# A change to a kernel

A Trainium2 kernel in Tile. Each change is traced through the code before it is run; then its result is given, and at the end why.

## The inputs

From the reference program:

~~~python
D_MODEL = 1024
BATCH = 1
SEQ = 1024
DEPTH = 1
CONV_WIDTH = D_MODEL // 2
RWKV_WIDTH = D_MODEL - CONV_WIDTH
RWKV_HEAD = 64
RWKV_HEADS = RWKV_WIDTH // RWKV_HEAD
CONV_K = 31
DECAY_LORA = 64
A_LORA = 64
GATE_LORA = 160
D_FF = 2816
FFN_CONV_K = 3
N_RWKV_IN = 3 * RWKV_WIDTH + DECAY_LORA + A_LORA + GATE_LORA
N_IN = 2 * CONV_WIDTH + N_RWKV_IN
RWKV_SPLITS = (RWKV_WIDTH, 2 * RWKV_WIDTH, 3 * RWKV_WIDTH,
               3 * RWKV_WIDTH + DECAY_LORA, 3 * RWKV_WIDTH + DECAY_LORA + A_LORA)
RMS_EPS = 1e-6
LN_EPS = 1e-5
LNX_EPS = 64e-5
kernel_name = 'hymba_conformer_rwkv7_convffn_adaln'
_drawn_inputs = setup_inputs
def setup_inputs(seed: int = 0) -> dict:
    key = jax.random.key(seed)
    ks = jax.random.split(key, 32)
    L = DEPTH
    nrm = lambda k, shape, s: jax.random.normal(k, shape, jnp.float32) * s
    return {
        'x': nrm(ks[0], (BATCH, SEQ, D_MODEL), 1.0),
        'c': nrm(ks[1], (BATCH, D_MODEL), 1.0),
        'ada_w': nrm(ks[2], (L, D_MODEL, 6 * D_MODEL), 0.5 * D_MODEL ** -0.5),
        'ada_b': nrm(ks[3], (L, 6 * D_MODEL), 0.02),
        'mix_pre_g': 1.0 + nrm(ks[4], (L, D_MODEL), 0.05),
        'mix_post_g': 1.0 + nrm(ks[5], (L, D_MODEL), 0.05),
        'w_in': nrm(ks[6], (L, D_MODEL, N_IN), D_MODEL ** -0.5),
        'conv_dw_w': nrm(ks[7], (L, CONV_K, CONV_WIDTH), CONV_K ** -0.5),
        'conv_dw_b': nrm(ks[8], (L, CONV_WIDTH), 0.02),
        'conv_ln_g': 1.0 + nrm(ks[9], (L, CONV_WIDTH), 0.05),
        'conv_ln_b': nrm(ks[10], (L, CONV_WIDTH), 0.02),
        'rwkv_mu': jax.random.uniform(ks[11], (L, N_RWKV_IN), jnp.float32),
        'w0': jax.random.uniform(ks[12], (L, RWKV_WIDTH), jnp.float32, minval=-5.0, maxval=1.0),
        'w2': nrm(ks[13], (L, DECAY_LORA, RWKV_WIDTH), 0.5 * DECAY_LORA ** -0.5),
        'a0': nrm(ks[14], (L, RWKV_WIDTH), 0.5),
        'a2': nrm(ks[15], (L, A_LORA, RWKV_WIDTH), 0.5 * A_LORA ** -0.5),
        'g2': nrm(ks[16], (L, GATE_LORA, RWKV_WIDTH), GATE_LORA ** -0.5),
        'k_k': 0.85 + nrm(ks[17], (L, RWKV_WIDTH), 0.05),
        'k_a': 1.0 + nrm(ks[18], (L, RWKV_WIDTH), 0.05),
        'r_k': nrm(ks[19], (L, RWKV_HEADS, RWKV_HEAD), 0.1),
        'lnx_g': 1.0 + nrm(ks[20], (L, RWKV_WIDTH), 0.05),
        'lnx_b': nrm(ks[21], (L, RWKV_WIDTH), 0.02),
        'w_out': nrm(ks[22], (L, D_MODEL, D_MODEL), D_MODEL ** -0.5),
        'ffn_pre_g': 1.0 + nrm(ks[23], (L, D_MODEL), 0.05),
        'ffn_post_g': 1.0 + nrm(ks[24], (L, D_MODEL), 0.05),
        'w_up': nrm(ks[25], (L, D_MODEL, 2 * D_FF), D_MODEL ** -0.5),
        'ffn_dw_w': nrm(ks[26], (L, FFN_CONV_K, 2 * D_FF), FFN_CONV_K ** -0.5),
        'ffn_dw_b': nrm(ks[27], (L, 2 * D_FF), 0.02),
        'w_down': nrm(ks[28], (L, D_FF, D_MODEL), D_FF ** -0.5),
    }
def setup_inputs(seed=0):
    import zlib
    import numpy as np
    out = dict(_drawn_inputs(seed))
    spreads = {}
    factors = {'mix_pre_g': 2.736,
     'mix_post_g': 3.394,
     'conv_dw_b': 7.297,
     'conv_ln_g': 15.844,
     'conv_ln_b': 38.348,
     'w2': 4.748,
     'k_k': 34.796,
     'k_a': 4.057,
     'lnx_g': 19.837,
     'lnx_b': 52.64,
     'ffn_pre_g': 2.963,
     'ffn_post_g': 4.189,
     'ffn_dw_b': 7.504}
    for name, (base, spread) in spreads.items():
        noise = np.random.default_rng([zlib.crc32(name.encode()), seed]).standard_normal(out[name].shape)
        drawn = base * np.exp(spread * noise) if base else spread * noise
        out[name] = __import__('jax').numpy.asarray(drawn.astype(out[name].dtype))
    for name, factor in factors.items():
        out[name] = (out[name] * factor).astype(out[name].dtype)
    return out
~~~

## The kernel

This version passes the check below. Lines that stand in the diff are not repeated here, as marked.

~~~python
import math
import numpy as np
import concourse.bass as bass
import concourse.tile as tile
from concourse import mybir
F32 = mybir.dt.float32
F32R = mybir.dt.float32r
AF = mybir.ActivationFunctionType
ALU = mybir.AluOpType
PSUM = bass.MemoryType.PSUM
DRAM = bass.MemoryType.DRAM
P = 128
D = 1024
T = 1024
HT = 512
NK = D // P
NC = HT // 64
CW = 512
NFF = 2816
NU = NFF // P
NM = 2 * NU
KC = 31
DEC = math.exp(-0.5)
_cols = {}
_n = 0
for _name, _k in (("c", 8), ("ada_b", 48), ("mix_pre_g", 8), ("mix_post_g", 8),
                  ("ffn_pre_g", 8), ("ffn_post_g", 8), ("conv_w", 4 * KC), ("conv_b", 4),
                  ("ln_g", 4), ("ln_b", 4), ("mu", 15), ("w0", 4), ("a0", 4), ("k_k", 4),
                  ("k_a", 4), ("r_k", 4), ("lnx_g", 4), ("lnx_b", 4), ("ffn_w", 3 * NM),
                  ("ffn_b", NM)):
    _cols[_name] = _n
    _n += _k
NPV = _n
_cc = {}
_m = 0
for _name, _k in (("ident", 128), ("bones", 128), ("cblk", 128), ("nmean", 128), ("m_mq", 64),
                  ("m_a", 64), ("m_off", 64), ("ones", 1), ("hind", 2), ("reset", 512)):
    _cc[_name] = _m
    _m += _k
NCC = _m
def constants():
    t = np.zeros((P, NCC), np.float32)
    i = np.arange(P)
    t[:, _cc["ident"]:_cc["ident"] + 128] = np.eye(P)
    blk = (i[:, None] // 64 == i[None, :] // 64).astype(np.float32)
    t[:, _cc["bones"]:_cc["bones"] + 128] = blk
    t[:, _cc["cblk"]:_cc["cblk"] + 128] = np.eye(P) - blk / 64
    t[:, _cc["nmean"]:_cc["nmean"] + 128] = -1.0 / CW
    s, u = i[:, None] % 64, np.arange(64)[None, :]
    t[:, _cc["m_mq"]:_cc["m_mq"] + 64] = u >= s
    t[:, _cc["m_a"]:_cc["m_a"] + 64] = u > s
    t[:, _cc["m_off"]:_cc["m_off"] + 64] = u // 16 > s // 16
    t[:, _cc["ones"]] = 1
    t[:64, _cc["hind"]] = 1
    t[64:, _cc["hind"] + 1] = 1
    t[:, _cc["reset"]:_cc["reset"] + 512] = (np.arange(512) % 64 != 0)
    return t
def build(nc, tc, I, O):
    V, S, G, TE = nc.vector, nc.scalar, nc.gpsimd, nc.tensor
    cp = tc.alloc_tile_pool(name="const", bufs=1)
    pv = cp.tile([P, NPV], F32, name="pv")
    nc.sync.dma_start(pv, I["pv"])
    cst = cp.tile([P, NCC], F32, name="cst")
    nc.scalar.dma_start(cst, I["cst"])
    w2a2 = cp.tile([P, 512], F32, name="w2a2")
    nc.scalar.dma_start(w2a2, I["w2a2"])
    g2t = cp.tile([P, 512], F32, name="g2t")
    nc.scalar.dma_start(g2t, I["g2a"])
    g2b = cp.tile([32, 512], F32, name="g2b")
    nc.scalar.dma_start(g2b, I["g2b"])
    def col(name, j=0, n=1):
        o = _cols[name] + j
        return pv[:, o:o + n]
    def cc(name, n):
        return cst[:, _cc[name]:_cc[name] + n]
    ident, bones, cblk, nmean = (cc(n, 128) for n in ("ident", "bones", "cblk", "nmean"))
    m_mq, m_a, m_off = (cc(n, 64) for n in ("m_mq", "m_a", "m_off"))
    ones, hind, reset = cc("ones", 1), cc("hind", 2), cc("reset", 512)
    eps = cp.tile([P, 4], F32, name="eps")
    for j, e in enumerate((1e-6, 1e-5, 64e-5, 0.0)):
        V.memset(eps[:, j:j + 1], e)
    EPS_RMS, EPS_LN, EPS_LNX, ZERO = (eps[:, j:j + 1] for j in range(4))
    om = cp.tile([P, 15], F32, name="om")
    V.tensor_scalar(om, col("mu", 0, 15), -1.0, 1.0, ALU.mult, ALU.add)
    oka = cp.tile([P, 4], F32, name="oka")
    V.tensor_scalar(oka, col("k_a", 0, 4), -1.0, 1.0, ALU.mult, ALU.add)
    sc = cp.tile([P, 8], F32, name="sc")
    S.activation(sc, col("c", 0, 8), AF.Silu, bias=ZERO)
    mod = cp.tile([P, 48], F32, name="mod")
    carry_q = cp.tile([P, 15], F32, name="carry_q")
    carry_u = cp.tile([P, 4, 30], F32, name="carry_u")
# ... lines 92 to 104 stand in the diff
        hi = wp.tile([P, n], F32R, name=f"wh_{name}", tag="wh")
        S.copy(hi, w)
        lo = wp.tile([P, n], F32R, name=f"wl_{name}", tag="wl")
        G.tensor_tensor(lo, w, hi.bitcast(F32), ALU.subtract)
        return hi, lo
    def split(hi, lo, src, hi_eng=None, lo_eng=None):
        if hi_eng is V:
            V.tensor_copy(hi, src)
        else:
            S.copy(hi, src)
        (lo_eng or V).tensor_tensor(lo, src, hi.bitcast(F32), ALU.subtract)
    def mm3(ps, w, x, first, last):
        (wh, wl), (xh, xl) = w, x
        TE.matmul(ps, wh, xh, start=first, stop=False)
# ... lines 119 to 156 stand in the diff
        for part in (1, 0):
            j = part * 8 + k
            w = wp.tile([P, 1024], F32, name=f"ada{j}", tag="w", bufs=2)
            nc.sync.dma_start(w, I["ada1"][2 * k + 1 - part])
            ps = bank(f"ada{j}")
            for kk in range(NK):
                TE.matmul(ps[:, 0:1], w[:, kk * P:(kk + 1) * P], sc[:, kk:kk + 1], start=kk == 0, stop=kk == NK - 1)
            V.tensor_tensor(mod[:, j:j + 1], ps[:, 0:1], col("ada_b", j), ALU.add)
            if part == 1:
                V.scalar_tensor_tensor(gm[:, k:k + 1], mod[:, j:j + 1], 1.0, col("mix_pre_g", k), ALU.add, ALU.mult)
    def modulate(x, rb, g, b, name):
        V.tensor_tensor(x, x, rb, ALU.mult)
        hh = hp.tile([P, HT], F32R, name=f"hh{name}", tag="hh")
        hl = hp.tile([P, HT], F32R, name=f"hl{name}", tag="hl")
        S.activation(hh, x, AF.Identity, scale=g, bias=b)
        G.tensor_scalar(x, x, g, b, ALU.mult, ALU.add)
        V.tensor_tensor(hl, x, hh.bitcast(F32), ALU.subtract)
        return hh, hl
# ... lines 175 to 183 stand in the diff
                else:
                    V.scalar_tensor_tensor(acc, w, sc[:, k:k + 1], acc, ALU.mult, ALU.add)
# ... lines 186 to 210 stand in the diff
            G.tensor_copy(q[:n, 0:1], carry_q[:n, j:j + 1])
        S.activation(q[:n, 1:], ps[:n], AF.Identity, scale=col("mu", j)[:n], bias=ZERO[:n])
        V.scalar_tensor_tensor(out, ps[:n], om[:n, j:j + 1], q[:n, 0:HT], ALU.mult, ALU.add)
        if half == 0:
            G.tensor_copy(carry_q[:n, j:j + 1], q[:n, HT:HT + 1])
# ... lines 216 to 224 stand in the diff
            G.tensor_copy(u[:, 0:30], carry_u[:, ct])
        V.tensor_tensor(u[:, 30:], pu, sg, ALU.mult)
        if half == 0:
# ... lines 228 to 239 stand in the diff
            V.tensor_scalar(acc, u[:, 0:HT], cw(0), col("conv_b", ct), ALU.mult, ALU.add)
            for k in range(1, KC):
# ... lines 242 to 261 stand in the diff
            nc.sync.dma_start(mixed[half][ct], accs[ct])
    def lora(h, half):
        la = rw.tile([P, HT], F32, name=f"la{half}", tag="la", bufs=1)
        shifted(in_tile(h, 8, f"la{half}"), half, 12, la)
        S.activation(la[:64], la[:64], AF.Tanh, bias=ZERO[:64])
        gd = rw.tile([P, HT], F32, name=f"gd{half}", tag="gd", bufs=1)
        shifted(in_tile(h, 9, f"gd{half}"), half, 13, gd)
        S.activation(gd, gd, AF.Sigmoid, bias=ZERO)
        ge = rw.tile([32, HT], F32, name=f"ge{half}", tag="ge", bufs=1)
        shifted(in_tile(h, 0, f"ge{half}", 32), half, 14, ge, 32)
        S.activation(ge, ge, AF.Sigmoid, bias=ZERO[:32])
        return la, gd, ge
    H0, H1 = slice(0, 64), slice(64, 128)
    def half_ops(f):
        f(H0, 0)
        f(H1, 1)
    def rwkv_pair(h, half, p, lo):
        la, gd, ge = lo
        n = f"{half}{p}"
        mt = lambda tag, bufs=1: rw.tile([P, HT], F32, name=f"{tag}{n}", tag=tag, bufs=bufs)
        k_ = mt("k")
        shifted(in_tile(h, 10 + 3 * p, f"k{n}"), half, 4 + p, k_)
        v_ = mt("v")
        shifted(in_tile(h, 11 + 3 * p, f"v{n}"), half, 8 + p, v_)
        r_ = mt("r")
        shifted(in_tile(h, 12 + 3 * p, f"r{n}"), half, p, r_)
        ps = bank(f"w{n}")
        TE.matmul(ps, w2a2[0:64, p * P:(p + 1) * P], la[0:64], start=True, stop=True)
        cs = mt("cs")
        S.activation(cs, ps, AF.Sigmoid, bias=col("w0", p))
        V.tensor_tensor_scan(cs, reset, cs, 0.0, ALU.mult, ALU.add)
        ep = rw.tile([P, NC, 65], F32, name=f"ep{n}", tag="ep", bufs=2)
        G.memset(ep[:, :, 0:1], 1.0)
        cs3 = cs.rearrange("p (c t) -> p c t", c=NC)
        S.activation(ep[:, :, 1:65], cs3, AF.Exp, scale=-DEC, bias=ZERO)
        einv = mt("einv")
        S.activation(einv, cs, AF.Exp, scale=DEC, bias=ZERO)
        e3, eprev = ep[:, :, 1:65], ep[:, :, 0:64]
        v3 = lambda t: t.rearrange("p (c t) -> p c t", c=NC)
        ps = bank(f"a{n}")
# ... lines 302 to 310 stand in the diff
        S.activation(m_, a_, AF.Identity, scale=col("k_a", p), bias=oka[:, p:p + 1])
        G.tensor_tensor(m_, m_, k_, ALU.mult)
        knew = m_
        rkp = wk.tile([P, NC, 3, 64], F32, name=f"rkp{n}", tag="rkp", bufs=2)
        bk = wk.tile([P, NC, 2, 64], F32, name=f"bk{n}", tag="bk", bufs=1)
        G.tensor_tensor(rkp[:, :, 0, :], v3(r_), e3, ALU.mult)
        half_ops(lambda r, hh: V.tensor_tensor(rkp[r, :, 1 + hh, :], v3(kkn)[r], eprev[r], ALU.mult))
        half_ops(lambda r, hh: V.tensor_tensor(bk[r, :, 1 - hh, :], v3(knew)[r], v3(einv)[r], ALU.mult))
        V.scalar_tensor_tensor(a_, a_, -1.0, kkn, ALU.mult, ALU.mult)
        half_ops(lambda r, hh: V.tensor_tensor(bk[r, :, hh, :], v3(a_)[r], v3(einv)[r], ALU.mult))
        V.scalar_tensor_tensor(r_, r_, col("r_k", p), knew, ALU.mult, ALU.mult)
        ps = bank(f"bo{n}")
        TE.matmul(ps, bones, r_, start=True, stop=True)
        bv = mt("bv", 2)
        V.tensor_tensor(bv, ps, v_, ALU.mult)
        at = wk.tile([P, NC, 64], F32, name=f"at{n}", tag="at", bufs=1)
        mq = wk.tile([P, NC, 2, 64], F32, name=f"mq{n}", tag="mq", bufs=2)
        bmask = lambda m, r, k: m[r].unsqueeze(1).broadcast_to([m[r].shape[0], k, 64])
# ... lines 329 to 369 stand in the diff
        pt = wk.tile([P, NC, 64], F32, name=f"ptl{n}", tag="pt", bufs=1)
# ... lines 371 to 377 stand in the diff
            nx = wk.tile([P, NC, 64], F32, name=f"wt{n}_{st}", tag="wt", bufs=3)
            V.tensor_tensor(nx, hb, dd[:, 1], ALU.add)
            cur = nx
# ... lines 381 to 393 stand in the diff
        for t_ in (zv, uv):
            S.copy(t_[H1, :, 0, :], vb[H1])
            S.copy(t_[H0, :, 1, :], vb[H0])
        if half == 0:
            V.memset(zv[H0, 0, 0, :], 0.0)
# ... lines 399 to 417 stand in the diff
            elif half == 0:
                V.scalar_tensor_tensor(carry_s[:, p], gps[:, 0:64], ep[:, c, 64:65], zp, ALU.mult, ALU.add)
            for r, hh in ((H0, 0), (H1, 1)):
# ... lines 421 to 431 stand in the diff
        TE.matmul(gb, g2t[:, p * P:(p + 1) * P], gd, start=True, stop=False)
        TE.matmul(gb, g2b[:, p * P:(p + 1) * P], ge, start=False, stop=True)
        V.scalar_tensor_tensor(ys, ys, col("lnx_b", p), gb, ALU.add, ALU.mult)
        nc.sync.dma_start(mixed[half][4 + p], ys)
    mixed = [[dr.tile([P, HT], F32, name=f"mx{half}_{k}") for k in range(8)] for half in range(2)]
    for half in range(2):
# ... lines 438 to 456 stand in the diff
    V.scalar_tensor_tensor(gf, mod[:, 32:40], 1.0, col("ffn_pre_g", 0, 8), ALU.add, ALU.mult)
    gpf = cp.tile([P, 8], F32, name="gpf")
    V.tensor_tensor(gpf, mod[:, 40:48], col("ffn_post_g", 0, 8), ALU.mult)
    x1d = [[dr.tile([P, HT], F32, name=f"x1{half}_{k}") for k in range(8)] for half in range(2)]
# ... lines 461 to 467 stand in the diff
            split(hh, hl, t)
            ins.append((hh, hl))
# ... lines 470 to 479 stand in the diff
    def residual(ms, half):
        rb = bcast(rstd(sumsq(ms, f"m{half}"), f"m{half}", ones, 1, 1.0 / D, EPS_RMS), f"m{half}", 1)
        for k in range(8):
            x = load_x(half, k, "xr")
            V.scalar_tensor_tensor(ms[k], ms[k], gpm[:, k:k + 1], rb, ALU.mult, ALU.mult)
            V.tensor_tensor(ms[k], ms[k], x, ALU.add)
# ... lines 486 to 492 stand in the diff
        rb = bcast(r, f"f{half}", 1)
        xs = ms if half == 0 else (load_x1(half, k, "xf") for k in range(8))
# ... lines 495 to 504 stand in the diff
            G.tensor_copy(z[:, 0:2], carry_z[:, m])
# ... lines 506 to 512 stand in the diff
        V.scalar_tensor_tensor(a, z[:, 0:HT], fw(0), a, ALU.mult, ALU.add)
        return a
    def up(h, half, fa):
        acts = []
        for j in range(NU):
            g_ = up_tile(h, half, j, fa)
            S.activation(g_, g_, AF.Silu, bias=ZERO)
            v_ = up_tile(h, half, NU + j, fa)
            V.tensor_tensor(g_, g_, v_, ALU.mult)
            ah = fa.tile([P, HT], F32R, name=f"ah{half}_{j}", tag="ah", bufs=NU)
            al = fa.tile([P, HT], F32R, name=f"al{half}_{j}", tag="al", bufs=NU)
            split(ah, al, g_)
# ... lines 525 to 551 stand in the diff
    fa = tc.alloc_tile_pool(name="fa", bufs=1, reuse_waits="tile")
    r0 = residual(m0, 0)
    m1 = out_proj(1)
    h = ffn_in(0, m0, r0)
    r1 = residual(m1, 1)
# ... lines 557 to 563 stand in the diff
def layout(inp):
    a = {k: np.asarray(v) for k, v in inp.items()}
    c = np.ascontiguousarray
    vec = lambda v: v.reshape(-1, P).T
    mu = a["rwkv_mu"][0]
    mu = np.concatenate([vec(mu[:1664 + 128]), np.pad(mu[1792:], (0, 96)).reshape(P, 1)], 1)
    taps = lambda w: w.reshape(w.shape[0], -1, P).transpose(2, 1, 0).reshape(P, -1)
    pv = np.concatenate([
        vec(a["c"][0]), vec(a["ada_b"][0]), vec(a["mix_pre_g"][0]), vec(a["mix_post_g"][0]),
        vec(a["ffn_pre_g"][0]), vec(a["ffn_post_g"][0]), taps(a["conv_dw_w"][0]),
        vec(a["conv_dw_b"][0]), vec(a["conv_ln_g"][0]), vec(a["conv_ln_b"][0]), mu,
        vec(a["w0"][0]), vec(a["a0"][0]), vec(a["k_k"][0]), vec(a["k_a"][0]),
        vec(a["r_k"][0].reshape(-1)), vec(a["lnx_g"][0]), vec(a["lnx_b"][0]),
        taps(a["ffn_dw_w"][0]), vec(a["ffn_dw_b"][0])], 1)
    mt = lambda w: w.reshape(w.shape[0] // P, P, -1, P).transpose(2, 1, 0, 3).reshape(-1, P, w.shape[0])
    w_in = a["w_in"][0]
    cols = []
    for t in range(4):
        cols += [t, 4 + t]
    cols += [20, 21]
    for p in range(4):
        cols += [12 + p, 16 + p, 8 + p]
    win = mt(w_in[:, :22 * P])[cols]
    winl = w_in[:, 22 * P:].reshape(8, P, 32).transpose(1, 0, 2).reshape(P, 256)
    ada = a["ada_w"][0]
    am = mt(ada[:, :2048])
    ada1 = am[[j for k in range(8) for j in (8 + k, k)]]
    ada2 = ada[:, 2048:].reshape(8, P, 4, 2, HT).transpose(2, 3, 0, 1, 4)
    return {
        "pv": c(pv), "cst": constants(),
        "w2a2": c(np.concatenate([a["w2"][0], a["a2"][0]], 0)),
        "g2a": c(a["g2"][0][:128]), "g2b": c(a["g2"][0][128:]),
# ... lines 596 to 602 stand in the diff
    from concourse.bass_utils import run_bass_kernel_spmd
    arrays = layout(inputs)
    nc = bacc.Bacc("TRN2", target_bir_lowering=False, num_devices=1)
    I = {n: nc.dram_tensor(n, a.shape, mybir.dt.from_np(a.dtype), kind="ExternalInput").ap() for n, a in arrays.items()}
    O = {"out": nc.dram_tensor("out", (2, 8, P, HT), F32, kind="ExternalOutput").ap()}
    with tile.TileContext(nc) as tc:
        build(nc, tc, I, O)
    r = run_bass_kernel_spmd(nc, [arrays], core_ids=[0])
    o = np.asarray(r.results[0]["out"])
    return np.ascontiguousarray(o.transpose(0, 3, 1, 2).reshape(1, T, D))
~~~

## The check

Each version is built for the chip and then run in the instruction-level simulator with its race detector on. The run must end, and the outputs must be finite and agree with the reference within bounds. A version can fail by a data race, a semaphore race, a deadlock, NaN or inf, wrong values, a read of memory that it has not written, or a refusal by the build. The simulator fills memory that was never written with NaN and refuses most reads of bytes that still belong to an earlier tile. Tile gives a tile its slot at its first write; tiles of one tag take their slots in the order in which the code first writes them, while other ready work may be reordered; a deadlock over slots is found when the kernel is built. The race detector takes semaphore waits and drains, with what follows from them, as order. Queue order serves between TensorE's matmuls and transposes, except in the row-tile case below; on another engine it does not order a compute instruction's write after an earlier compute instruction's read, whatever the distance. It also counts as data races, when nothing orders them, two engines on one PSUM bank and 32-partition quadrant, reads included; two matmuls from different row tiles of one tiling mode into one bank and quadrant; and two Pool instructions in which different Q7 cores both read or both write the same 16 partitions, the cores being counted from each operand's start partition. A wait on an engine's compute instruction covers its earlier compute instructions. Most reads of SBUF or PSUM bytes last written under another tensor's name are refused, padding included.

## Change 1, to the kernel above

~~~diff
--- before.py
+++ after.py
@@ -92,13 +92,12 @@
     carry_z = cp.tile([P, NM, 2], F32, name="carry_z")
     carry_s = cp.tile([P, 4, 64], F32, name="carry_s")
     ps_pool = tc.alloc_tile_pool(name="ps", bufs=8, space=PSUM)
-    def bank(name):
-        return ps_pool.tile([P, 512], F32, name=name, tag="b")
+    def bank(name, tag="s", bufs={"m": 3, "s": 2, "w": 1, "c": 1, "y": 1}):
+        return ps_pool.tile([P, 512], F32, name=name, tag=tag, bufs=bufs[tag])
     wp = tc.alloc_tile_pool(name="w", bufs=3)
     dr = tc.alloc_tile_pool(name="dr", bufs=1, space=DRAM)
-    gp = tc.alloc_tile_pool(name="g", bufs=18)
-    def slot(name, n=HT):
-        return gp.tile([P, n], F32, name=name, tag="g")
+    def slot(pool, tag, name, n=HT, bufs=1):
+        return pool.tile([P, n], F32, name=f"{tag}_{name}", tag=tag, bufs=bufs)
     def weight(src, name, n=1024):
         w = wp.tile([P, n], F32, name=f"w_{name}", tag="w", bufs=2)
         nc.sync.dma_start(w, src)
@@ -119,38 +118,40 @@
         TE.matmul(ps, wh, xl, start=False, stop=False)
         TE.matmul(ps, wl, xh, start=False, stop=last)
     hp = tc.alloc_tile_pool(name="hp", bufs=8)
-    def load_x(half, k, name="x"):
-        t = slot(f"{name}{half}_{k}")
+    xp = tc.alloc_tile_pool(name="xp", bufs=1)
+    def load_x(half, k, name="x", pool=xp, bufs=2):
+        t = slot(pool, "x", f"{name}{half}_{k}", bufs=bufs)
         nc.sync.dma_start(t, I["xT"][half, k])
         return t
-    def rstd(acc, name, rhs, nh, scale, epsv, guard=None):
+    def rstd(acc, name, rhs, nh, scale, epsv, guard=None, tag="x"):
         cps = bank(f"c_{name}")
         for tt in range(4):
             TE.matmul(cps[:, tt * nh:(tt + 1) * nh], acc[:, tt * P:(tt + 1) * P], rhs, start=True, stop=True)
-        r = cp.tile([P, 4 * nh], F32, name=f"r_{name}", tag="rs", bufs=8)
+        r = cp.tile([P, 4 * nh], F32, name=f"r_{name}", tag=f"rs{tag}", bufs=2)
         S.activation(r, cps[:, :4 * nh], AF.Sqrt, bias=epsv, scale=scale)
         if guard is not None:
             V.tensor_scalar_max(r, r, guard)
         V.reciprocal(r, r)
         return r
-    def bcast(r, name, nh):
+    def bcast(r, name, nh, rx=None):
         rb = bank(f"rb_{name}")
         if nh > 1:
-            rx = slot(f"rx_{name}").rearrange("p (a j) -> p a j", a=4)
+            rx = rx.rearrange("p (a j) -> p a j", a=4)
             V.tensor_copy(rx.rearrange("p a (h j) -> p (a h) j", h=nh), r.unsqueeze(2).broadcast_to([P, 4 * nh, P // nh]))
         for tt in range(4):
             lt = rx[:, tt] if nh > 1 else r[:, tt:tt + 1].broadcast_to([P, P])
             TE.matmul(rb[:, tt * P:(tt + 1) * P], lt, ident, start=True, stop=True)
         return rb
     def sumsq(tiles, name):
-        acc = slot(f"sa_{name}")
+        acc = slot(xp, "xa", name)
         for k, t in enumerate(tiles):
-            sq = acc if k == 0 else slot(f"sq_{name}{k}")
+            sq = acc if k == 0 else slot(xp, "sq", f"{name}{k}", bufs=2)
             S.activation(sq, t, AF.Square, bias=ZERO)
             if k:
                 V.tensor_tensor(acc, acc, sq, ALU.add)
         return acc
-    x0 = [load_x(0, k) for k in range(NK)]
+    x0p = tc.alloc_tile_pool(name="x0p", bufs=1)
+    x0 = [load_x(0, k, pool=x0p, bufs=8) for k in range(NK)]
     rx0 = rstd(sumsq(x0, "x0"), "x0", ones, 1, 1.0 / D, EPS_RMS)
     gm = cp.tile([P, 8], F32, name="gm")
     for k in range(NK):
@@ -175,9 +176,9 @@
     def ada_rest(g):
         ps = bank(f"adr{g}")
         for z in range(2):
-            acc = slot(f"adacc{g}{z}")
+            acc = slot(cv, "ctmp", f"adacc{g}{z}", bufs=3)
             for k in range(NK):
-                w = wp.tile([P, HT], F32, name=f"ad{g}{z}_{k}", tag="w", bufs=2)
+                w = slot(cv, "ctmp", f"ad{g}{z}_{k}", bufs=3)
                 nc.sync.dma_start(w, I["ada2"][g, z, k])
                 if k == 0:
                     V.tensor_scalar(acc, w, sc[:, 0:1], None, ALU.mult)
@@ -186,25 +187,24 @@
             for m in range(4):
                 TE.matmul(ps[:, 4 * z + m:4 * z + m + 1], acc[:, m * P:(m + 1) * P], ones, start=True, stop=True)
         V.tensor_tensor(mod[:, 16 + 8 * g:24 + 8 * g], ps[:, 0:8], col("ada_b", 16 + 8 * g, 8), ALU.add)
-    rw = tc.alloc_tile_pool(name="rw", bufs=1)
-    wk = tc.alloc_tile_pool(name="wk", bufs=1)
-    sd = [dr.tile([P, 2, HT], F32, name=f"sd{i}") for i in range(4)]
-    zero = slot("zero")
+    cv = tc.alloc_tile_pool(name="cv", bufs=1, side="right")
+    sd = [dr.tile([2, 2, NC, 64, 64], F32, name=f"sd{i}") for i in range(4)]
+    zero = slot(cv, "ctmp", "zero", bufs=3)
     V.memset(zero, 0.0)
     for i in range(4):
         for j in range(2):
-            nc.scalar.dma_start(sd[i][:, j, :], zero)
+            nc.sync.dma_start(sd[i][j].rearrange("h c r t -> (h c r t)").rearrange("(p f) -> p f", p=P), zero)
     def in_tile(h, m, name, n=P):
         if n == P:
             hi, lo = weight(I["w_in"][m], name)
         else:
             hi, lo = weight(I["w_inl"], name, n * NK)
-        ps = bank(f"p_{name}")
+        ps = bank(f"p_{name}", "m")
         for k in range(NK):
             mm3(ps[:n], (hi[:, k * n:(k + 1) * n], lo[:, k * n:(k + 1) * n]), h[k], k == 0, k == NK - 1)
         return ps
     def shifted(ps, half, j, out, n=P):
-        q = slot(f"q{half}_{j}", HT + 1)
+        q = slot(rw, "q", f"{half}_{j}", HT + 1, bufs=2)
         if half == 0:
             G.memset(q[:n, 0:1], 0.0)
         else:
@@ -216,9 +216,9 @@
     def glu(h, half, ct):
         pu = in_tile(h, 2 * ct, f"u{half}_{ct}")
         pg = in_tile(h, 2 * ct + 1, f"ug{half}_{ct}")
-        sg = slot(f"usg{half}_{ct}")
+        sg = slot(cv, "ctmp", f"u{half}_{ct}", bufs=3)
         S.activation(sg, pg, AF.Sigmoid, bias=ZERO)
-        u = slot(f"glu{half}_{ct}", 30 + HT)
+        u = slot(cv, "glu", f"{half}_{ct}", 30 + HT, bufs=4)
         if half == 0:
             G.memset(u[:, 0:30], 0.0)
         else:
@@ -228,12 +228,12 @@
             G.tensor_copy(carry_u[:, ct], u[:, HT:HT + 30])
         return u
     def conv(u, half, ct):
-        acc = slot(f"cacc{half}_{ct}")
+        acc = slot(cv, "cacc", f"{half}_{ct}", bufs=4)
         cw = lambda k: col("conv_w", ct * KC + k)
         if ct == 3:
             S.activation(acc, u[:, 0:HT], AF.Identity, scale=cw(0), bias=col("conv_b", ct))
             for k in range(1, KC):
-                t = slot(f"ct{half}_{k}")
+                t = slot(cv, "ctmp", f"{half}_{k}", bufs=3)
                 S.activation(t, u[:, k:k + HT], AF.Identity, scale=cw(k), bias=ZERO)
                 G.tensor_tensor(acc, acc, t, ALU.add)
         else:
@@ -242,20 +242,20 @@
                 V.scalar_tensor_tensor(acc, u[:, k:k + HT], cw(k), acc, ALU.mult, ALU.add)
         return acc
     def conv_norm(accs, half):
-        s = slot(f"cs{half}")
+        s = slot(cv, "ctmp", f"s{half}", bufs=3)
         V.tensor_tensor(s, accs[0], accs[1], ALU.add)
         V.tensor_tensor(s, s, accs[2], ALU.add)
         V.tensor_tensor(s, s, accs[3], ALU.add)
         mean = bank(f"cm{half}")
         TE.matmul(mean, nmean, s, start=True, stop=True)
-        s2 = slot(f"cs2{half}")
+        s2 = slot(cv, "ctmp", f"s2{half}", bufs=3)
         for ct in range(4):
             V.tensor_tensor(accs[ct], accs[ct], mean, ALU.add)
-            sq = s2 if ct == 0 else slot(f"csq{half}_{ct}")
+            sq = s2 if ct == 0 else slot(cv, "ctmp", f"sq{half}_{ct}", bufs=3)
             S.activation(sq, accs[ct], AF.Square, bias=ZERO)
             if ct:
                 G.tensor_tensor(s2, s2, sq, ALU.add)
-        rb = bcast(rstd(s2, f"cv{half}", ones, 1, 1.0 / CW, EPS_LN), f"cv{half}", 1)
+        rb = bcast(rstd(s2, f"cv{half}", ones, 1, 1.0 / CW, EPS_LN, tag="c"), f"cv{half}", 1)
         for ct in range(4):
             V.tensor_tensor(accs[ct], accs[ct], rb, ALU.mult)
             S.activation(accs[ct], accs[ct], AF.Silu, scale=col("ln_g", ct), bias=col("ln_b", ct))
@@ -302,9 +302,9 @@
         TE.matmul(ps, w2a2[64:128, p * P:(p + 1) * P], la[64:128], start=True, stop=True)
         a_ = mt("a")
         S.activation(a_, ps, AF.Sigmoid, bias=col("a0", p))
-        sq = slot(f"ksq{n}")
+        sq = slot(rw, "t", f"ksq{n}", bufs=2)
         S.activation(sq, k_, AF.Square, scale=col("k_k", p), bias=ZERO)
-        rb = bcast(rstd(sq, f"kk{n}", hind, 2, 1.0, ZERO, guard=1e-12), f"kk{n}", 2)
+        rb = bcast(rstd(sq, f"kk{n}", hind, 2, 1.0, ZERO, guard=1e-12, tag="k"), f"kk{n}", 2, slot(rw, "t", f"kx{n}", bufs=2))
         kkn = mt("kkn")
         V.scalar_tensor_tensor(kkn, k_, col("k_k", p), rb, ALU.mult, ALU.mult)
         m_ = mt("m")
@@ -329,41 +329,40 @@
         for c in range(0, NC, 4):
             cs4 = slice(c, c + 4)
             for r, hh, o in ((H0, 0, H1), (H1, 1, H0)):
-                ps = bank(f"s{n}_{c}{hh}").rearrange("p (c x t) -> p c x t", c=4, x=2)
+                ps = bank(f"s{n}_{c}{hh}", "w").rearrange("p (c x t) -> p c x t", c=4, x=2)
                 for d in range(4):
                     TE.matmul(ps[:, d], bk[r, c + d], rkp[r, c + d, 0:2 + hh:1 + hh, :], start=True, stop=True)
                 V.tensor_tensor(mq[:, cs4, hh, :], ps[:, :, 0, :], bmask(m_mq, slice(0, P), 4), ALU.mult)
                 V.tensor_tensor(at[r, cs4], ps[r, :, 1, :], bmask(m_a, r, 4), ALU.mult)
                 V.tensor_tensor(rkp[o, cs4, 1 + hh, :], ps[o, :, 1, :], bmask(m_a, o, 4), ALU.mult)
-        sa = dr.tile([P, NC, 64], F32, name=f"sa{n}", tag="sa", bufs=2)
-        nc.gpsimd.dma_start(sa, at)
+        sa = dr.tile([2, NC, 64, 64], F32, name=f"sa{n}", tag="sa", bufs=2)
+        for r, hh in ((H0, 0), (H1, 1)):
+            nc.sync.dma_start(sa[hh].rearrange("c s t -> s c t"), at[r])
         ab = wk.tile([64, 16, 16], F32, name=f"ab{n}", tag="ab", bufs=1)
-        sa5 = sa.rearrange("(h b s) c (e t) -> h b e c s t", h=2, b=4, e=4)
-        for hh in range(2):
-            for b in range(4):
-                nc.gpsimd.dma_start(ab[hh * 32 + b * 8:hh * 32 + b * 8 + 8], sa5[hh, b, b])
+        sa5 = sa.rearrange("h c (b s) (e t) -> b e (h c) s t", b=4, e=4)
+        for b in range(4):
+            nc.sync.dma_start(ab[b * 16:b * 16 + 16], sa5[b, b])
         dm = wk.tile([64, 2, 16, 16], F32, name=f"dm{n}", tag="dm", bufs=1)
         V.memset(dm[:, 0], 0.0)
         V.memset(dm[:, 0].rearrange("p a b -> p (a b)")[:, 0:256:17], 1.0)
         for s_ in range(15):
-            tm = wk.tile([64, 64], F32, name=f"dt{n}_{s_}", tag="dtmp", bufs=2)
+            tm = wk.tile([64, 64], F32, name=f"dt{n}_{s_}", tag="dtmp", bufs=1)
             nr, ncol = 15 - s_, s_ + 1
             tv = tm[:, :nr * ncol].rearrange("p (a b) -> p a b", a=nr)
             V.tensor_tensor(tv, ab[:, s_, s_ + 1:16].unsqueeze(2).broadcast_to([64, nr, ncol]),
                             dm[:, 0, s_, 0:ncol].unsqueeze(1).broadcast_to([64, nr, ncol]), ALU.mult)
             V.tensor_tensor(dm[:, 0, s_ + 1:16, 0:ncol], dm[:, 0, s_ + 1:16, 0:ncol], tv, ALU.add)
         V.tensor_copy(dm[:, 1].rearrange("p s t -> p t s"), dm[:, 0])
-        sdi = sd[p]
+        dd = wk.tile([P, 2, NC, 64], F32, name=f"dd{n}", tag="dd", bufs=1)
         for x in range(2):
-            sx = sdi[:, x, :].rearrange("(h b r) (c e t) -> h b e c r t", h=2, b=4, e=4, c=NC)
-            for hh in range(2):
-                for b in range(4):
-                    nc.gpsimd.dma_start(sx[hh, b, b], dm[hh * 32 + b * 8:hh * 32 + b * 8 + 8, x])
-        dd = wk.tile([P, 2, NC, 64], F32, name=f"dd{n}", tag="dd", bufs=1)
-        nc.gpsimd.dma_start(dd.rearrange("p x c t -> p x (c t)"), sdi)
+            sx = sd[p][x].rearrange("h c (b r) (e t) -> b e (h c) r t", b=4, e=4)
+            for b in range(4):
+                nc.sync.dma_start(sx[b, b], dm[b * 16:b * 16 + 16, x])
+            for r, hh in ((H0, 0), (H1, 1)):
+                nc.sync.dma_start(dd[r, x], sd[p][x, hh].rearrange("c r t -> r c t"))
         G.tensor_tensor(at, at, bmask(m_off, slice(0, P), NC), ALU.mult)
         RW = (H0, H1)
-        pb = bank(f"pt{n}").rearrange("p (c t) -> p c t", c=NC)
+        pb = bank(f"pt{n}", "w").rearrange("p (c t) -> p c t", c=NC)
         for c in range(NC):
             for r in RW:
                 TE.matmul(pb[r, c], at[r, c], dd[r, 0, c], start=True, stop=True)
@@ -371,7 +370,7 @@
         S.copy(pt, pb)
         cur = dd[:, 1]
         for st in range(3):
-            hb = bank(f"hn{n}_{st}").rearrange("p (c t) -> p c t", c=NC)
+            hb = bank(f"hn{n}_{st}", "w").rearrange("p (c t) -> p c t", c=NC)
             for c in range(NC):
                 for r in RW:
                     TE.matmul(hb[r, c], pt[r, c], cur[r, c], start=True, stop=True)
@@ -381,13 +380,13 @@
         wt = cur
         bkt = wk.tile([P, NC, P], F32, name=f"bkt{n}", tag="bkt", bufs=1)
         for c in range(0, NC, 4):
-            tb = bank(f"tb{n}_{c}").rearrange("p (c j) -> p c j", c=4)
+            tb = bank(f"tb{n}_{c}", "w").rearrange("p (c j) -> p c j", c=4)
             for d in range(4):
                 TE.transpose(out=tb[:, d], in_=bk[:, c + d].rearrange("p x t -> p (x t)"), identity=ident)
             S.copy(bkt[:, c:c + 4], tb)
         uv = wk.tile([P, NC, 2, 64], F32, name=f"uv{n}", tag="uv", bufs=1)
-        zv = wk.tile([P, NC, 2, 64], F32, name=f"zv{n}", tag="zv", bufs=2)
-        vb = bank(f"vb{n}").rearrange("p (c i) -> p c i", c=NC)
+        zv = wk.tile([P, NC, 2, 64], F32, name=f"zv{n}", tag="zv", bufs=1)
+        vb = bank(f"vb{n}", "w").rearrange("p (c i) -> p c i", c=NC)
         for c in range(NC):
             TE.matmul(vb[H1, c], v_[H0, c * 64:(c + 1) * 64], cblk[H0, 0:64], start=True, stop=True)
             TE.matmul(vb[H0, c], v_[H1, c * 64:(c + 1) * 64], cblk[H1, 64:128], start=True, stop=True)
@@ -399,19 +398,19 @@
             V.memset(zv[H1, 0, 1, :], 0.0)
         else:
             half_ops(lambda r, hh: S.copy(zv[r, 0, hh, :], carry_s[r, p]))
-        yb = bank(f"y{n}").rearrange("p (c t) -> p c t", c=NC)
+        yb = bank(f"y{n}", "y").rearrange("p (c t) -> p c t", c=NC)
         for c in range(NC):
-            rps = bank(f"rh{n}_{c}")
+            rps = bank(f"rh{n}_{c}", "c")
             half_ops(lambda r, hh: TE.matmul(rps[r, 0:64], rkp[:, c, 1 + hh, :], zv[:, c, hh, :], start=True, stop=True))
-            rs = wk.tile([P, 64], F32, name=f"rs{n}_{c}", tag="rsb", bufs=2)
+            rs = wk.tile([P, 64], F32, name=f"rs{n}_{c}", tag="rsb", bufs=1)
             V.tensor_copy(rs, rps[:, 0:64])
-            ups = bank(f"u{n}_{c}")
+            ups = bank(f"u{n}_{c}", "c")
             half_ops(lambda r, hh: TE.matmul(ups[r, 0:64], wt[r, c], rs[r], start=True, stop=True))
             S.copy(uv[H0, c, 0, :], ups[H0, 0:64])
             V.tensor_copy(uv[H1, c, 1, :], ups[H1, 0:64])
             zp = wk.tile([P, 64], F32, name=f"zp{n}_{c}", tag="zp", bufs=2)
             half_ops(lambda r, hh: S.activation(zp[r], zv[r, c, hh, :], AF.Identity, scale=ep[r, c, 64:65], bias=ZERO[r]))
-            gps = bank(f"g{n}_{c}")
+            gps = bank(f"g{n}_{c}", "c")
             half_ops(lambda r, hh: TE.matmul(gps[r, 0:64], bkt[:, c, r], uv[:, c, hh, :], start=True, stop=True))
             if c + 1 < NC:
                 half_ops(lambda r, hh: V.scalar_tensor_tensor(zv[r, c + 1, hh, :], gps[r, 0:64], ep[r, c, 64:65], zp[r], ALU.mult, ALU.add))
@@ -421,11 +420,11 @@
                 TE.matmul(yb[r, c], uv[:, c, hh, :], mq[:, c, hh, :], start=True, stop=False)
                 TE.matmul(yb[r, c], zv[r, c, hh, :], rkp[r, c, 0, :], start=False, stop=True)
         ybf = yb.rearrange("p c t -> p (c t)")
-        ysq = slot(f"ysq{n}")
+        ysq = slot(rw, "yt", f"q{n}")
         S.activation(ysq, ybf, AF.Square, bias=ZERO)
-        ys = slot(f"ys{n}")
+        ys = slot(rw, "ys", f"{n}", bufs=1)
         S.copy(ys, ybf)
-        rb = bcast(rstd(ysq, f"y{n}", hind, 2, 1.0 / 64, EPS_LNX), f"y{n}", 2)
+        rb = bcast(rstd(ysq, f"y{n}", hind, 2, 1.0 / 64, EPS_LNX, tag="y"), f"y{n}", 2, slot(rw, "yt", f"x{n}"))
         V.tensor_tensor(ys, ys, rb, ALU.mult)
         V.scalar_tensor_tensor(ys, ys, col("lnx_g", p), bv, ALU.mult, ALU.add)
         gb = bank(f"gt{n}")
@@ -438,19 +437,25 @@
         if half == 0:
             xs, r = x0, rx0
         else:
-            r = rstd(sumsq((load_x(1, k, "xs") for k in range(NK)), "x1"), "x1", ones, 1, 1.0 / D, EPS_RMS)
+            r = r1
             xs = (load_x(1, k) for k in range(NK))
         rb = bcast(r, f"x{half}", 1)
         h = [modulate(x, rb, gm[:, k:k + 1], mod[:, k:k + 1], f"{half}_{k}") for k, x in enumerate(xs)]
+        if half == 0:
+            x0p.release()
+            rw = tc.alloc_tile_pool(name="rw", bufs=1, reuse_waits="tile")
+            wk = tc.alloc_tile_pool(name="wk", bufs=1)
         glus = [glu(h, half, ct) for ct in range(4)]
         lo = lora(h, half)
-        accs = []
         for p in range(4):
             rwkv_pair(h, half, p, lo)
-            accs.append(conv(glus[p], half, p))
-            if p % 2 == 0:
-                ada_rest(2 * half + p // 2)
+        accs = [conv(glus[p], half, p) for p in range(4)]
+        if half == 0:
+            r1 = rstd(sumsq((load_x(1, k, "xs") for k in range(NK)), "x1"), "x1", ones, 1, 1.0 / D, EPS_RMS)
         conv_norm(accs, half)
+        if half == 0:
+            for g in range(4):
+                ada_rest(g)
     gpm = cp.tile([P, 8], F32, name="gpm")
     V.tensor_tensor(gpm, mod[:, 16:24], col("mix_post_g", 0, 8), ALU.mult)
     gf = cp.tile([P, 8], F32, name="gf")
@@ -461,7 +466,7 @@
     def out_proj(half):
         ins = []
         for k in range(8):
-            t = slot(f"mx{half}_{k}")
+            t = slot(xp, "x", f"mx{half}_{k}", bufs=2)
             nc.sync.dma_start(t, mixed[half][k])
             hh = hp.tile([P, HT], F32R, name=f"oh{half}{k}", tag="hh")
             hl = hp.tile([P, HT], F32R, name=f"ol{half}{k}", tag="hl")
@@ -470,10 +475,10 @@
         ms = []
         for m in range(8):
             hi, lo = weight(I["w_out"][m], f"o{half}{m}")
-            ps = bank(f"o{half}{m}")
+            ps = bank(f"o{half}{m}", "m")
             for k in range(8):
                 mm3(ps, (hi[:, k * P:(k + 1) * P], lo[:, k * P:(k + 1) * P]), ins[k], k == 0, k == 7)
-            t = slot(f"m{half}_{m}")
+            t = slot(mo, "mo", f"{half}_{m}", bufs=8)
             S.copy(t, ps)
             ms.append(t)
         return ms
@@ -486,7 +491,7 @@
             nc.sync.dma_start(x1d[half][k], ms[k])
         return rstd(sumsq(ms, f"f{half}"), f"f{half}", ones, 1, 1.0 / D, EPS_RMS)
     def load_x1(half, k, name):
-        t = slot(f"{name}{half}_{k}")
+        t = slot(xp, "x", f"{name}{half}_{k}", bufs=2)
         nc.sync.dma_start(t, x1d[half][k])
         return t
     def ffn_in(half, ms, r):
@@ -495,10 +500,10 @@
         return [modulate(x, rb, gf[:, k:k + 1], mod[:, 24 + k:25 + k], f"f{half}_{k}") for k, x in enumerate(xs)]
     def up_tile(h, half, m, fa):
         hi, lo = weight(I["w_up"][m], f"up{half}{m}")
-        ps = bank(f"up{half}{m}")
+        ps = bank(f"up{half}{m}", "m")
         for k in range(8):
             mm3(ps, (hi[:, k * P:(k + 1) * P], lo[:, k * P:(k + 1) * P]), h[k], k == 0, k == 7)
-        z = slot(f"z{half}_{m}", HT + 2)
+        z = slot(fa, "z", f"{half}_{m}", HT + 2, bufs=2)
         if half == 0:
             G.memset(z[:, 0:2], 0.0)
         else:
@@ -506,7 +511,7 @@
         S.copy(z[:, 2:], ps)
         if half == 0:
             G.tensor_copy(carry_z[:, m], z[:, HT:HT + 2])
-        a = slot(f"za{half}_{m}")
+        a = slot(fa, "za", f"{half}_{m}", bufs=3)
         fw = lambda k: col("ffn_w", 3 * m + k)
         S.activation(a, ps, AF.Identity, scale=fw(2), bias=col("ffn_b", m))
         V.scalar_tensor_tensor(a, z[:, 1:HT + 1], fw(1), a, ALU.mult, ALU.add)
@@ -525,27 +530,25 @@
             acts.append((ah, al))
         return acts
     def down(acts, half):
-        pss = [bank(f"d{half}{m}") for m in range(8)]
-        for k in range(NU):
-            hi, lo = weight(I["w_down"][k], f"dn{half}{k}")
-            for m in range(8):
-                mm3(pss[m], (hi[:, m * P:(m + 1) * P], lo[:, m * P:(m + 1) * P]), acts[k], k == 0, k == NU - 1)
         fs = []
         for m in range(8):
-            t = slot(f"f{half}_{m}")
-            (S.copy if m % 2 else V.tensor_copy)(t, pss[m])
+            ps = bank(f"d{half}{m}", "m")
+            for j, (k0, k1) in enumerate(((0, 8), (8, 16), (16, NU))):
+                n = (k1 - k0) * P
+                hi, lo = weight(I["w_down"][m, :, k0 * P:k1 * P], f"dn{half}{m}{j}", n)
+                for k in range(k0, k1):
+                    o = (k - k0) * P
+                    mm3(ps, (hi[:, o:o + P], lo[:, o:o + P]), acts[k], k == 0, k == NU - 1)
+            t = slot(mo, "mo", f"f{half}_{m}", bufs=8)
+            S.copy(t, ps)
             fs.append(t)
         rb = bcast(rstd(sumsq(fs, f"d{half}"), f"d{half}", ones, 1, 1.0 / D, EPS_RMS), f"d{half}", 1)
         for k in range(8):
             V.scalar_tensor_tensor(fs[k], fs[k], gpf[:, k:k + 1], rb, ALU.mult, ALU.mult)
             V.tensor_tensor(fs[k], fs[k], load_x1(half, k, "xo"), ALU.add)
             nc.sync.dma_start(O["out"][half, k], fs[k])
-    gpm = cp.tile([P, 8], F32, name="gpm")
-    V.tensor_tensor(gpm, mod[:, 16:24], col("mix_post_g", 0, 8), ALU.mult)
-    gf = cp.tile([P, 8], F32, name="gf")
-    V.scalar_tensor_tensor(gf, mod[:, 32:40], 1.0, col("ffn_pre_g", 0, 8), ALU.add, ALU.mult)
-    gpf = cp.tile([P, 8], F32, name="gpf")
-    V.tensor_tensor(gpf, mod[:, 40:48], col("ffn_post_g", 0, 8), ALU.mult)
+    cv.release()
+    mo = tc.alloc_tile_pool(name="mo", bufs=1, side="right", reuse_waits="tile")
     m0 = out_proj(0)
     wk.release()
     rw.release()
@@ -557,7 +560,7 @@
     down(up(h, 0, fa), 0)
     h = ffn_in(1, m1, r1)
     down(up(h, 1, fa), 1)
-    for pool in (fa, hp, gp, dr, wp):
+    for pool in (fa, mo, xp, hp, dr, wp):
         pool.release()
     ps_pool.release()
     cp.release()
@@ -596,7 +599,7 @@
         "xT": c(a["x"][0].T.reshape(8, P, 2, HT).transpose(2, 0, 1, 3)),
         "ada1": c(ada1), "ada2": c(ada2), "w_in": c(win), "w_inl": c(winl),
         "w_out": c(mt(a["w_out"][0])), "w_up": c(mt(a["w_up"][0])),
-        "w_down": c(a["w_down"][0].reshape(NU, P, D)),
+        "w_down": c(mt(a["w_down"][0])),
     }
 def kernel(**inputs):
     import concourse.bacc as bacc
~~~

### Trace

1. Inventory, hunk by hunk.
 - `bank`: one PSUM tag "b" of 8 becomes m:3, s:2, w:1, c:1, y:1. `slot` now takes pool, tag and bufs; pool `g` (18 slots) disappears.
 - `load_x`, `rstd`, `bcast`, `sumsq`: pool `xp` with tags x(2), xa(1), sq(2); tags `rs{tag}` with 2 slots; `x0p` holds 8.
 - `ada_rest`, `cv`, `sd`, `zero`: right-side pool with ctmp(3), glu(4), cacc(4); `sd` gets shape [2,2,NC,64,64]; DMAs move to sync.
 - `in_tile`, `shifted`, glu, conv, `conv_norm`: new tags.
 - `rwkv_pair`: DRAM layouts of `sa` and `sd`, block order in `ab` and `dm`; fewer buffers for dtmp, zv, rsb; PSUM tags w, c, y.
 - Half loop: `x0p` released, `rw` and `wk` allocated there; conv after all pairs; `r1` early; `ada_rest` after half 0.
 - `out_proj`, `up_tile`, `down`: outputs in `mo` tag "mo" with bufs=8; z and za in `fa`; `down` loops m outermost; `w_down` layout follows.
 - Duplicate gpm/gf/gpf removed; release list changed.

2. PSUM count: 3+2+1+1+1 = 8 tiles of 512 fp32, 2 KiB each, which matches the 8 banks per partition that the Trainium skill's PSUM page gives. Can "c" with one slot stall? In `rwkv_pair`, `rps` is copied to `rs` before `ups` is written, `ups` is copied to `uv` before `gps`, and `gps` is consumed before the next `rps`. It rotates. Tag "s": `rstd` needs one, `bcast` a second, and `cps` is read by the Sqrt before `rb`. `gb` comes after `rb` is consumed by `V.tensor_tensor(ys, ys, rb, ALU.mult)`. `glu` holds pu and pg, two of three "m".

3. DRAM bounce. `sa[hh]` is [c,s,t], written as "c s t -> s c t" from `at[r]` [64,8,64]; the shapes agree. `sa5[b,b]` is [(h c)=16, s=16, t=16] into `ab[b*16:b*16+16]` [16,16,16], four blocks for 64 partitions. `sx[b,b]` takes `dm[b*16:b*16+16, x]` in the same order, and `dd[r,x]` reads [r,c,t]. The off-diagonal blocks of `sd` come from `zero`: 2·8·64·64 = 65536 = 128·512. So every byte of `sd` has a writer under its own name.

4. SBUF during the pairs, from printed tiles padded to 32 B.
 - cp about 15488; wp 8192+12288+12288 = 32768; hp 32768; xp 10240.
 - rw: eight single tags 16384, bv 4096, ep 4160, la/gd/ge 6144, q 4160, t 4096, yt+ys 4096, in all 43136.
 - wk: rkp 12288, bk 4096, at 2048, mq 8192, ab 1024, dm 2048, dtmp 256, dd 4096, pt 2048, wt 6144, bkt/uv/zv 12288, rsb+zp 768, in all 55296.
 - cv: 6144+8704+8192 = 23040.
 - Total 212736, against about 208 KiB = 212992. It fits narrowly on the printed lines, with elided lines unable to be counted.
 - FFN phase: 15488+32768+32768+10240, mo 16384, fa 90112+4160+6144 = 100416; total 208064. It fits.

5. Pool stack. Left side: cp, wp, dr, hp, xp, x0p; `x0p` is on top when released, then rw, wk. `wk.release()`, `rw.release()`, then `fa`. The end list fa, xp, hp, dr, wp is in reverse order on the left, `mo` alone on the right. `cv.release()` precedes `mo`.

6. ctmp with 3 slots. `ada_rest`: acc holds one, w alternates over two, each freed by its accumulate. `conv_norm`: s is freed after the mean matmul, s2 holds one, sq rotates. conv with ct 3 only rotates t. These advance. `x` with 2 slots in half 1: each is consumed by `modulate` before a third is needed, and all 8 hh slots stay live only through `in_tile`.

7. The "rsx" tag, 2 slots. `r1` (x1) lives from the end of half 0 until half 1's bcast; no other rsx tile is written between. Later r0 lives until `ffn_in(0)`, and only after that come the two for `residual(m1, 1)`. No stall.

8. "mo" with 8 slots. The call order in printed lines is `m0 = out_proj(0)`, `r0 = residual(m0, 0)`, `m1 = out_proj(1)`, `h = ffn_in(0, m0, r0)`. `out_proj(0)` writes m0[0..7], filling all 8. Is m0 dead when m1[0] is first written? `residual` rewrites it in place and stores to `x1d`, but `xs = ms if half == 0 else (...)` makes `ffn_in(0, ...)` use m0 itself. `modulate` multiplies x in place, reads it for hh, rewrites it, and reads it for hl. So m0[0] is released only after `modulate` of k=0, which is later in the code than m1[0]'s first write, `S.copy(t, ps)`.

9. Can the scheduler run `modulate` first? Its `S.activation(hh, x, ...)` needs an "hh" slot in `hp` (bufs=8). `out_proj(1)` writes eight `oh1{k}` tiles with tag "hh" earlier in the code, so those hold all 8. They are free only after the last matmul that reads them: every group m = 0..7 uses all of `ins`.

10. Can the 8 groups finish without m1 being written? `ps = bank(f"o{half}{m}", "m")` has 3 slots. Groups 0, 1, 2 can run into three banks. Group 3 needs a bank, released only by `S.copy(t, ps)` of m1[0], which needs an "mo" slot. That needs m0[0] released, which needs `modulate`'s hh, which needs group 7 done, which needs group 3. The cycle closes: m1[0] copy → m0[0] → hh slot → group 3 → m1[0] copy. The earlier 18-slot pool held both m0 and m1, and the removed 8-bank tag was also wider.

11. Remaining: `down`'s fs tiles wait for m1, whose last use is in `residual(m1, 1)`, earlier in code; that one closes. The `w_down` slices of 1024, 1024 and 768 columns match `mt(w_down)` [8,128,2816], and the `wp` tiles hold them.

12. Weighing: the cycle over mo, hh and the m banks stands on printed lines and holds for every schedule, since first writes within a tag follow code order. It is met at build, before any data race or value could appear. The tight space sum is the only rival for an earlier stop. The forecast is a deadlock over slots.

Verdict before the run: it deadlocks (chance of passing: 3 in 100).

### Result

The version deadlocked.

~~~text
DeadlockException: Deadlock detected!
Tile z_0_1_7724 (needed by I-7725, InstMemset from kernel.py::508) is waiting for a slot of tag 'z' of pool 'fa' (bufs=2); all of that tag's slots are held by z_0_0_7640, z_0_22_7680.
Tile x_xr1_2_7548 (needed by I-7549, InstDMACopy from kernel.py::124) is waiting for a slot of tag 'x' of pool 'xp' (bufs=2); all of that tag's slots are held by x_xr1_0_7538, x_xr1_1_7543.
Tile mo_1_0_7216 (needed by I-7217, InstTensorCopy from kernel.py::482) is waiting for a slot of tag 'mo' of pool 'mo' (bufs=8); all of that tag's slots are held by mo_0_0_6792, mo_0_1_6825, mo_0_2_6858, mo_0_3_6891, mo_0_4_6924, mo_0_5_6957, mo_0_6_6990, mo_0_7_7023.
Tile o13_7290 (needed by I-7291, InstMatmult from kernel.py::117) is waiting for a slot of tag 'm' of pool 'ps' (bufs=3); all of that tag's slots are held by o10_7191, o11_7224, o12_7257.
Tile hhf0_0_7455 (needed by I-7457, InstActivation from kernel.py::172) is waiting for a slot of tag 'hh' of pool 'hp' (bufs=8); all of that tag's slots are held by oh10_7139, oh11_7145, oh12_7151, oh13_7157, oh14_7163, oh15_7169, oh16_7175, oh17_7181.
Tile wh_o16_7385 (needed by I-7386, InstTensorCopy from kernel.py::105) is waiting for a slot of tag 'wh' of pool 'w' (bufs=3); all of that tag's slots are held by wh_o13_7286, wh_o14_7319, wh_o15_7352.
Tile w_up00_7609 (needed by I-7610, InstDMACopy from kernel.py::103) is waiting for a slot of tag 'w' of pool 'w' (bufs=2); all of that tag's slots are held by w_o16_7383, w_o17_7416.
If the tiles on a line above must be live at the same time, raise bufs= for their tag or give some of them another tag.
  line 611, in kernel: with tile.TileContext(nc) as tc:
~~~

## Trying a fix

Steps 8 to 10 found this fault: mo_1_0 waits for eight mo_0 tiles, hhf0_0 for oh10 to oh17, and o13 for o10 to o12. The repair must end half 0's use of mo before `out_proj(1)`; rereading `x1d` does so and keeps the order of calls.

~~~diff
--- before.py
+++ after.py
@@ -497,5 +497,5 @@
     def ffn_in(half, ms, r):
         rb = bcast(r, f"f{half}", 1)
-        xs = ms if half == 0 else (load_x1(half, k, "xf") for k in range(8))
+        xs = (load_x1(half, k, "xf") for k in range(8))
         return [modulate(x, rb, gf[:, k:k + 1], mod[:, 24 + k:25 + k], f"f{half}_{k}") for k, x in enumerate(xs)]
     def up_tile(h, half, m, fa):
~~~

The last use of each m0 tile is now in `residual(m0, 0)`, before m1 is written, so all groups of `out_proj(1)` can finish and free the hh slots. The reloaded tiles rotate through two x slots, each freed by `modulate`, and hold the values just stored. No space is added. The remaining risk is a race or value fault in the DRAM bounce or pool reuse that the deadlock hid; passing is likelier than not. Chance of passing: 80 in 100.

The patched version passed the check.

The run confirms that one line cures the fault; the patched version was not run on a chip. "The repair must end half 0's use of mo" is too wide: `slot(mo, "mo", f"f{half}_{m}", bufs=8)` in `down` uses mo for half 0 later, and only m0's use had to end. Nor is that the only possible repair. Given up is the direct use of m0 in `ffn_in`: eight tiles are read back from `x1d`. The parameter `ms` there is now unused.

## Why change 1 failed

By the check's rule, tiles of one tag are first written in code order. A full tag therefore advances only if a holder's last reader can run without a slot that is itself waiting for that tag's next write. Before the change, pool `g` with 18 slots had room for m0 and m1 together, so the copies out of PSUM in `out_proj(1)` did not wait for `ffn_in(0, m0, r0)`.

On a chip. The build stops while the instructions are being ordered, so no program exists and nothing reaches a chip.

The trace in hindsight. The forecast was right, and steps 8 to 10 decided it. The sums recount: 15488 bytes in cp, 43136 in rw, 55296 in wk, 212736 in all, just under about 208 KiB; the FFN phase gives 208064. Step 4 leaned on left-out lines, as it says, and step 12 kept the space sum as a rival. The patched version has the same pools and tags and passed, so that doubt is closed for the build, as is the stack order of step 5, and the DRAM layouts of step 3 held in the simulator. The trace named no second fault, and the run of the patched version showed none.

To carry over. When a shared pool is split into small per-tag pools, list for each full tag the last readers of the tiles that hold it, and check whether all of them wait, directly or through other tags (here "hh"), for work that is itself waiting to write the full tag. Follow the PSUM tag in the same ring, since three banks for eight groups closed it here.
